# A change to a kernel

A Trainium2 kernel in Tile for eight cores. Each change is traced through the code before it is run; then its result is given, and at the end why.

## The inputs

From the reference program:

~~~python
D_MODEL = 1024
BATCH = 1
SEQ = 1024
DEPTH = 1
HEAD_DIM = 64
N_HEADS_MIX = 8
BRANCH_WIDTH = N_HEADS_MIX * HEAD_DIM
N_BRANCHES = 3
IDX_HEADS = 16
IDX_DIM = 64
TOPK_MAX = 256
Q_BLOCK = 128
D_FF = 4 * D_MODEL
LN_EPS = 1e-5
DEEPNORM_ALPHA = (2.0 * DEPTH) ** 0.25
DEEPNORM_BETA = (8.0 * DEPTH) ** -0.25
FORGET_BIAS_MEAN = 3.0
IN_SIZES = (
    BRANCH_WIDTH, BRANCH_WIDTH, BRANCH_WIDTH,
    IDX_HEADS * IDX_DIM, IDX_DIM, IDX_HEADS,
    BRANCH_WIDTH, BRANCH_WIDTH, BRANCH_WIDTH,
    N_HEADS_MIX,
    BRANCH_WIDTH, BRANCH_WIDTH, BRANCH_WIDTH,
    N_BRANCHES * D_MODEL,
)
V_SECTIONS = (2, 8, 12)
IN_COLS = sum(IN_SIZES)
kernel_name = 'hybrid_dsa_fox_stickbreak_gated_deepnorm'
_drawn_inputs = setup_float32
def setup_float32(seed: int = 0) -> dict:
    key = jax.random.key(0)
    ks = jax.random.split(key, 12)
    x = jax.random.normal(ks[0], (BATCH, SEQ, D_MODEL), jnp.float32)
    sec_keys = jax.random.split(ks[1], len(IN_SIZES))
    secs = []
    for i, size in enumerate(IN_SIZES):
        sc = D_MODEL ** -0.5 * (DEEPNORM_BETA if i in V_SECTIONS else 1.0)
        secs.append(jax.random.normal(sec_keys[i], (DEPTH, D_MODEL, size), jnp.float32) * sc)
    w_in = jnp.concatenate(secs, axis=-1)
    b_forget = FORGET_BIAS_MEAN + 0.5 * jax.random.normal(ks[2], (DEPTH, N_HEADS_MIX), jnp.float32)
    w_branch = jax.random.normal(ks[3], (DEPTH, N_BRANCHES, BRANCH_WIDTH, D_MODEL), jnp.float32) * (BRANCH_WIDTH ** -0.5 * DEEPNORM_BETA)
    w_out = jax.random.normal(ks[4], (DEPTH, D_MODEL, D_MODEL), jnp.float32) * (D_MODEL ** -0.5 * DEEPNORM_BETA)
    ln1_g = 1.0 + 0.05 * jax.random.normal(ks[5], (DEPTH, D_MODEL), jnp.float32)
    ln1_b = 0.02 * jax.random.normal(ks[6], (DEPTH, D_MODEL), jnp.float32)
    w_ff1 = jax.random.normal(ks[7], (DEPTH, D_MODEL, D_FF), jnp.float32) * (D_MODEL ** -0.5 * DEEPNORM_BETA)
    w_ff2 = jax.random.normal(ks[8], (DEPTH, D_FF, D_MODEL), jnp.float32) * (D_FF ** -0.5 * DEEPNORM_BETA)
    ln2_g = 1.0 + 0.05 * jax.random.normal(ks[9], (DEPTH, D_MODEL), jnp.float32)
    ln2_b = 0.02 * jax.random.normal(ks[10], (DEPTH, D_MODEL), jnp.float32)
    return {'x': x, 'w_in': w_in, 'b_forget': b_forget, 'w_branch': w_branch, 'w_out': w_out,
            'ln1_g': ln1_g, 'ln1_b': ln1_b, 'w_ff1': w_ff1, 'w_ff2': w_ff2,
            'ln2_g': ln2_g, 'ln2_b': ln2_b}
def setup_float32(seed=0):
    import zlib
    import numpy as np
    out = dict(_drawn_inputs(seed))
    spreads = {}
    factors = {'b_forget': 64.0, 'ln1_b': 2.736, 'ln2_b': 2.924}
    for name, (base, spread) in spreads.items():
        noise = np.random.default_rng([zlib.crc32(name.encode()), seed]).standard_normal(out[name].shape)
        drawn = base * np.exp(spread * noise) if base else spread * noise
        out[name] = __import__('jax').numpy.asarray(drawn.astype(out[name].dtype))
    for name, factor in factors.items():
        out[name] = (out[name] * factor).astype(out[name].dtype)
    return out
def setup_inputs():
    return {k: jnp.asarray(v).astype(jnp.bfloat16) for k, v in setup_float32(0).items()}
~~~

## The kernel

This version passes the check below. Parts that the changes do not touch are left out, as marked.

~~~python
import concourse.bass as bass
from concourse import mybir
BF = mybir.dt.bfloat16
F32 = mybir.dt.float32
ACT = mybir.ActivationFunctionType
ALU = mybir.AluOpType
AX = mybir.AxisListType
NEG = -1.0e30
ALPHA = 2.0 ** 0.25
EPS = 1e-5
N_BIS = 13
GROUPS = [list(range(8))]
def input_shard_spec():
    return {}
def kernel(tc, ins, outs):
# ... lines 16 to 18 left out
    w_in = ins["w_in"][0]
    w_branch = ins["w_branch"][0]
    pid = nc.partition_id()
    SYNC = mybir.DependencyInfo(mybir.DependencyClass.Sync, mybir.DependencyReason.DATA)
    dsp = bass.ds
    def wait_for(later, earlier):
        tc.add_manual_dep(later.ins, earlier.ins.name, SYNC, reason="prefetch order")
    from contextlib import ExitStack
    with ExitStack() as ctx:
        sb = ctx.enter_context(tc.sbuf_pool(name="sb", bufs=1))
        ps = ctx.enter_context(tc.psum_pool(name="ps", bufs=1))
        def T(name, shape, dt=BF, tag=None, bufs=1):
            return sb.tile(list(shape), dt, name=name, tag=tag or name, bufs=bufs)
        def big(name):
            return ps.tile([128, 1024], F32, name=name, tag="pbig", bufs=2)
        def bigb(name):
            return ps.tile([128, 1024], BF, name=name, tag="psm", bufs=4)
        def sm(name, shape=(128, 512)):
            return ps.tile(list(shape), F32, name=name, tag="psm", bufs=4)
        def kslice(w, lo, n):
            return w[:, lo : lo + n].rearrange("(t p) c -> p t c", p=128)
        def headcols(base, n=64):
            return w_in[:, dsp(pid * n + base, n)].rearrange("(t p) c -> p t c", p=128)
        def exchange(dst, src, stream, gather=False):
            with tc.collective(replica_groups=GROUPS, shared_outs=[dst], sems=1, stream=stream) as cc:
                (recv,) = cc.sems
                if gather:
                    inc = cc.remote_dma_broadcast_einops(dst, src, remote_sem=recv, repeat="R p f -> S p R f")
# ... lines 47 to 83 stand in the diff
        nc.vector.memset(caus[:, 897:1024], 0.0)
        select(caus[:, 896:1024], ALU.is_ge, NEG, 0, [[-1, 128]], 1)
        ngD = T("ngD", [128, 128])
        nc.vector.tensor_copy(out=ngD[:], in_=caus[:, 896:1024])
# ... lines 88 to 151 stand in the diff
            p = big(name)
            for n in range(2):
                for d in range(8):
# ... lines 155 to 228 stand in the diff
        mid = T("mid", [128, N_BIS + 1], F32)
# ... lines 230 to 237 stand in the diff
                                           in1=caus[:, dsp(896 - pid * 128, 1024)], op0=ALU.subtract, op1=ALU.add)
            nc.vector.tensor_reduce(out=st[:, 1:2], in_=sc[:], axis=AX.X, op=ALU.max)
            nc.vector.tensor_scalar(out=steps[:], in0=powt[:], scalar1=st[:, 1:2], scalar2=None, op0=ALU.mult)
            nc.vector.tensor_copy(out=mid[:, 0:1], in_=steps[:, 0:1])
            for j in range(N_BIS):
                nc.vector.tensor_scalar(out=junk[:], in0=sc[:], scalar1=mid[:, j : j + 1], scalar2=None, op0=ALU.is_ge,
                                        op1=ALU.add, accum_out=cnt[:, j : j + 1])
                nc.vector.tensor_scalar(out=st[:, 4:5], in0=cnt[:, j : j + 1], scalar1=255.5,
                                        scalar2=steps[:, j : j + 1], op0=ALU.is_ge, op1=ALU.mult)
                nc.vector.scalar_tensor_tensor(out=mid[:, j + 1 : j + 2], in0=st[:, 4:5], scalar=mid[:, j : j + 1],
# ... lines 248 to 254 stand in the diff
            nc.vector.scalar_tensor_tensor(out=cl[:], in0=cnt[:], scalar=255.5, in1=cnt[:], op0=ALU.is_lt, op1=ALU.mult)
            nc.vector.max(out=v8[:], in_=vv[:])
            nc.vector.tensor_reduce(out=st[:, 7:8], in_=cl[:], axis=AX.X, op=ALU.max)
            nc.vector.tensor_scalar(out=st[:, 8:9], in0=st[:, 7:8], scalar1=-1.0, scalar2=256.0, op0=ALU.mult,
                                    op1=ALU.add)
            nc.vector.tensor_scalar(out=st[:, 9:10], in0=st[:, 8:9], scalar1=8.0, scalar2=None, op0=ALU.min)
            nc.vector.scalar_tensor_tensor(out=oh[:], in0=io8[:], scalar=st[:, 9:10], in1=v8[:], op0=ALU.is_equal,
                                           op1=ALU.mult, accum_out=st[:, 10:11])
# ... lines 263 to 289 stand in the diff
            pT = sm("pT", (8, 128))
            nc.tensor.transpose(pT[0:n], src, identf[:])
            hi = T("hi" + nm, [128, 128], tag="hi")
            lo = T("lo" + nm, [128, 128], tag="lo")
            nc.vector.tensor_copy(out=hi[64 : 64 + n], in_=pT[0:n])
            nc.vector.tensor_copy(out=hi[96 : 96 + n], in_=pT[0:n])
            nc.vector.tensor_tensor(out=lo[96 : 96 + n], in0=pT[0:n], in1=hi[96 : 96 + n], op=ALU.subtract)
            for p0, s_ in ((64, hi), (96, lo)):
                nc.vector.tensor_tensor(out=dst[p0 : p0 + n, c0 : c0 + 128 * n].rearrange("p (a b) -> p a b", a=n),
                                        in0=s_[p0 : p0 + n].unsqueeze(1).to_broadcast([n, n, 128]),
                                        in1=blk[p0 : p0 + n, 0:n].unsqueeze(2).to_broadcast([n, n, 128]), op=ALU.mult)
        def max_pass(Q, K, masks, neg, rs):
            for r in rs:
                w = 128 * (r + 1)
                p = big("pmx") if w > 512 else sm("pmx1")
                for lo in range(0, w, 512):
                    hi = min(w, lo + 512)
                    nc.tensor.matmul(p[:, lo:hi], lhsT=Q[:, r * 128 : r * 128 + 128], rhs=K[:, lo:hi], start=True,
                                     stop=False, skip_group_check=True)
                    masks(p, r, lo, hi)
                nc.vector.tensor_reduce(out=neg[:, r : r + 1], in_=p[:, 0:w], axis=AX.X, op=ALU.max, negate=True)
        def softmax_av(Q, K, mask, bias, v, dst, c, nm):
            po = sm("po" + nm)
            nk = 4 * c + 4
            for kt in range(nk):
                q0 = max(0, kt - 4 * c) * 128
                pz = sm("pz" + nm)
                nc.tensor.matmul(pz[:, q0:512], lhsT=K[:, kt * 128 : kt * 128 + 128],
                                 rhs=Q[:, 512 * c + q0 : 512 * c + 512], start=True, stop=False, skip_group_check=True)
                mask(pz, c, kt, q0)
                pf = T("pf", [128, 512], tag="pf", bufs=4)
                if bias is None:
                    nc.scalar.activation(out=pf[:, q0:512], in_=pz[:, q0:512], func=ACT.Exp)
                else:
# ... lines 324 to 371 stand in the diff
            nc.gpsimd.tensor_tensor(out=pre[:, t : t + 1], in0=pre[:, t - 1 : t], in1=sp[:, t - 1 : t], op=ALU.add)
        pc = sm("pc", (128, 8))
# ... lines 374 to 414 stand in the diff
                if not last:
                    nc.tensor.matmul(pz[:, lq0:512], lhsT=nones[:], rhs=ls[:, lq0:512], start=False, stop=True,
# ... lines 417 to 424 stand in the diff
                    else:
                        nls = T("nls", [128, 512], tag="nls", bufs=2)
                        if q0 < lq0:
# ... lines 428 to 436 stand in the diff
                                           in1=p[:, n * 512 : n * 512 + 512].rearrange("p (a b) -> p a b", a=4),
                                           op0=ALU.add, op1=ALU.mult)
        mg = [T("mg%d" % j, [128, 1024], tag="rl", bufs=4) for j in range(3)]
        pf_, ps_ = big("puf"), big("pus")
        for n in range(2):
            for h in range(8):
                for o, p in ((0, pf_), (1, ps_)):
                    nc.tensor.matmul(p[:, n * 512 : n * 512 + 512], lhsT=OFSr[64 * o : 64 * o + 64, h],
                                     rhs=wbfs[64 * o : 64 * o + 64, h, n * 512 : n * 512 + 512], start=h == 0, stop=h == 7)
            gated(pf_, 1, n, mg[1])
            gated(ps_, 2, n, mg[2])
            nc.gpsimd.tensor_tensor(out=mg[1][:, n * 512 : n * 512 + 512], in0=mg[1][:, n * 512 : n * 512 + 512],
                                    in1=mg[2][:, n * 512 : n * 512 + 512], op=ALU.add)
        lng = []
        for nm, tg in (("ln1_g", "KF1"), ("ln1_b", "KF2"), ("ln2_g", "QS"), ("ln2_b", "KS")):
            t_ = T(nm, [128, 1024], tag=tg)
# ... lines 453 to 467 stand in the diff
                nc.tensor.matmul(pua[:, n * 512 : n * 512 + 512], lhsT=OA2[:, j],
                                 rhs=wba[:, j, n * 512 : n * 512 + 512], start=j == 0, stop=j == 3)
            gated(pua, 0, n, mg[0])
            nc.vector.tensor_tensor(out=mg[0][:, n * 512 : n * 512 + 512], in0=mg[0][:, n * 512 : n * 512 + 512],
                                    in1=mg[1][:, n * 512 : n * 512 + 512], op=ALU.add)
        mT = T("mT", [128, 8, 128], tag="B2")
        py = big("py")
        for n in range(2):
# ... lines 476 to 482 stand in the diff
            for n in range(2):
                nc.tensor.matmul(py[:, n * 512 : n * 512 + 512], lhsT=mT[:, d], rhs=wo[:, d, n * 512 : n * 512 + 512],
                                 start=d == 0, stop=d == 7)
        def stats(r, nm):
            bs = T("bs" + nm, [128, 2, 6], F32)
            for n in range(2):
# ... lines 489 to 499 stand in the diff
                                           op1=ALU.add)
        mv = stats(r1, "1")
        xn = T("xn", [128, 1024], tag="rl", bufs=4)
        x1b = T("x1b", [128, 1024], tag="A2")
        x1T = T("x1T", [128, 8, 128], tag="QF")
        for n in range(2):
            cs = slice(n * 512, n * 512 + 512)
            nc.vector.tensor_scalar(out=xn[:, cs], in0=r1[:, cs], scalar1=mv[:, 0:1], scalar2=mv[:, 3:4],
                                    op0=ALU.subtract, op1=ALU.mult)
            nc.vector.tensor_tensor(out=xn[:, cs], in0=xn[:, cs], in1=lng[0][:, cs], op=ALU.mult)
            nc.vector.tensor_tensor(out=x1b[:, cs], in0=xn[:, cs], in1=lng[1][:, cs], op=ALU.add)
# ... lines 511 to 517 stand in the diff
            ph = sm("ph")
            for j in range(4):
                f = 4 * g + j
                for d in range(8):
                    nc.tensor.matmul(ph[:, j * 128 : j * 128 + 128],
                                     lhsT=w1[f // 8][:, d, (f % 8) * 128 : (f % 8) * 128 + 128],
                                     rhs=x1T[:, d], start=d == 0, stop=d == 7)
            hr = T("hr", [128, 512], tag="pf", bufs=4)
# ... lines 526 to 538 left out
        mv = stats(r2, "2")
# ... lines 540 to 550 left out
~~~

## The check

Each version is built for the chip and then run in the instruction-level simulator with its race detector on. The run must end, and the outputs must be finite and agree with the reference within bounds. A version can fail by a data race, a semaphore race, a deadlock, NaN or inf, wrong values, a read of memory that it has not written, or a refusal by the build. The simulator fills memory that was never written with NaN and refuses most reads of bytes that still belong to an earlier tile. Tile gives a tile its slot at its first write; tiles of one tag take their slots in the order in which the code first writes them, while other ready work may be reordered; a deadlock over slots is found when the kernel is built.

## Change 1, to the kernel above

~~~diff
--- before.py
+++ after.py
@@ -47,37 +47,41 @@
                 else:
                     inc = cc.remote_dma_broadcast_einops(dst, src, remote_sem=recv, rearrange="R p S f -> S p R f")
                 cc.wait_inc(recv, inc, acquire=[dst])
-        nc.scalar.preload_act_table_set("natural_log_exp_and_others")
-        wsm = T("wsm", [128, 8, 1248], tag="S2")
-        WQI, WKI, WQK, WV, WG = 0, 128, 256, 640, 856
-        WQIs = [0]
-        nc.sync.dma_start(out=wsm[:, :, WQI : WQI + 128], in_=headcols(1536, 128))
+        nc.scalar.preload_act_table_set("softplus")
+        wsm = T("wsm", [128, 8, 1112], tag="S3")
+        WKI, WQK, WV, WG = 0, 128, 512, 728
+        xown = T("xown", [128, 1024])
+        nc.sync.dma_start(out=xown[:], in_=x[dsp(pid * 128, 128), :])
+        wqi = T("wqi", [128, 8, 1024], tag="S1")
+        for j in range(4):
+            nc.sync.dma_start(out=wqi[:, :, 256 * j : 256 * j + 256], in_=kslice(w_in, 1536 + 256 * j, 256))
+        nc.sync.dma_start(out=wsm[:, :, WV + 200 : WV + 216], in_=kslice(w_in, 2624, 16))
         nc.sync.dma_start(out=wsm[:, :, WKI : WKI + 64], in_=kslice(w_in, 2560, 64))
-        xs = []
+        xs = T("xs", [128, 8, 1024], tag="S4")
         for t in range(8):
-            xt_ = T("xt_", [128, 1024], tag="rl", bufs=4)
-            nc.sync.dma_start(out=xt_[:], in_=x[t * 128 : (t + 1) * 128])
-            xs.append(xt_)
+            nc.sync.dma_start(out=xs[:, t], in_=x[t * 128 : (t + 1) * 128])
+        for j, base in ((0, 0), (1, 512)):
+            nc.sync.dma_start(out=wsm[:, :, WQK + 64 * j : WQK + 64 * j + 64], in_=headcols(base))
         nc.sync.dma_start(out=wsm[:, :, WV + 192 : WV + 200], in_=kslice(w_in, 4176, 8))
-        nc.sync.dma_start(out=wsm[:, :, WV + 200 : WV + 216], in_=kslice(w_in, 2624, 16))
         for j, base in enumerate((1024, 3664, 5208)):
             nc.sync.dma_start(out=wsm[:, :, WV + 64 * j : WV + 64 * j + 64], in_=headcols(base))
-        for j, base in enumerate((0, 512, 2640, 3152, 4184, 4696)):
+        for j, base in ((4, 4184), (5, 4696), (2, 2640), (3, 3152)):
             nc.sync.dma_start(out=wsm[:, :, WQK + 64 * j : WQK + 64 * j + 64], in_=headcols(base))
         for j in range(3):
             nc.sync.dma_start(out=wsm[:, :, WG + 128 * j : WG + 128 * j + 128], in_=headcols(5720 + 1024 * j, 128))
         bfb = T("bfb", [128, 8])
         nc.sync.dma_start(out=bfb[:], in_=ins["b_forget"][0].partition_broadcast(128))
-        xown = T("xown", [128, 1024])
-        nc.sync.dma_start(out=xown[:], in_=x[dsp(pid * 128, 128), :])
-        ident = T("ident", [128, 128])
+        ident4 = T("ident4", [128, 4, 128])
+        ident = ident4[:, 0]
         identf = T("identf", [128, 128], F32)
         def select(t_, op, fill, base, pattern, mult):
             nc.gpsimd.affine_select(out=t_, in_=t_, compare_op=op, fill=fill, base=base, pattern=pattern,
                                     channel_multiplier=mult)
         nc.vector.memset(identf[:], 1.0)
         select(identf[:], ALU.is_equal, 0.0, 0, [[-1, 128]], 1)
-        nc.vector.tensor_copy(out=ident[:], in_=identf[:])
+        nc.vector.tensor_copy(out=ident4[:, 0], in_=identf[:])
+        for j in range(1, 4):
+            nc.gpsimd.tensor_copy(out=ident4[:, j], in_=identf[:])
         caus = T("caus", [128, 1920], tag="H4")
         nc.vector.memset(caus[:, 0:897], 0.0)
         nc.vector.memset(caus[:, 1024:1920], NEG)
@@ -88,64 +92,68 @@
         io8 = T("io8", [128, 8], F32)
         powt = T("powt", [128, N_BIS + 1], F32)
         for j in range(8):
-            nc.vector.memset(io8[:, j : j + 1], float(j + 1))
+            nc.gpsimd.memset(io8[:, j : j + 1], float(j + 1))
         for j in range(N_BIS + 1):
-            nc.vector.memset(powt[:, j : j + 1], 2.0 ** -(j + 1))
+            nc.gpsimd.memset(powt[:, j : j + 1], 2.0 ** -(j + 1))
         ngT = T("ngT", [128, 128])
         ngTs = T("ngTs", [128, 128])
-        nc.vector.memset(ngT[:], 0.0)
-        nc.vector.memset(ngTs[:], 0.0)
+        nc.gpsimd.memset(ngT[:], 0.0)
+        nc.gpsimd.memset(ngTs[:], 0.0)
         select(ngT[:], ALU.is_ge, NEG, 0, [[1, 128]], -1)
         select(ngTs[:], ALU.is_gt, NEG, 0, [[1, 128]], -1)
         ntri = T("ntri", [128, 128])
-        nc.vector.memset(ntri[:], -1.0)
+        nc.gpsimd.memset(ntri[:], -1.0)
         select(ntri[:], ALU.is_ge, 0.0, 0, [[-1, 128]], 1)
         utri = T("utri", [128, 128], F32)
-        nc.vector.memset(utri[:], 1.0)
+        nc.gpsimd.memset(utri[:], 1.0)
         select(utri[:], ALU.is_ge, 0.0, 0, [[1, 128]], -1)
         onesf = T("onesf", [128, 128], F32)
-        nc.vector.memset(onesf[:], 1.0)
+        nc.gpsimd.memset(onesf[:], 1.0)
         nones = T("nones", [128, 128])
-        nc.vector.memset(nones[:], -1.0)
+        nc.gpsimd.memset(nones[:], -1.0)
         blk = T("blk", [128, 8])
         for p0 in (64, 96):
-            nc.vector.memset(blk[p0 : p0 + 8], 1.0)
+            nc.gpsimd.memset(blk[p0 : p0 + 8], 1.0)
             select(blk[p0 : p0 + 8], ALU.is_equal, 0.0, 0, [[-1, 8]], 1)
         slt = T("slt", [2, 8], F32)
         for h in range(8):
-            nc.vector.memset(slt[:, h : h + 1], 2.0 ** -(h + 1))
+            nc.gpsimd.memset(slt[:, h : h + 1], 2.0 ** -(h + 1))
         slc = T("slc", [2, 1], F32)
         nc.vector.tensor_copy(out=slc[:], in_=slt[:, dsp(pid, 1)])
-        kq = T("kq", [2, 2, 1024], tag="F4")
+        kq = T("kq", [2, 2, 1024], tag="S6")
         kp = T("kp", [1, 1024], F32, tag="E4")
         nc.gpsimd.iota(kp[:], pattern=[[8, 128], [0, 8]], base=0, channel_multiplier=0,
                        allow_small_or_imprecise_dtypes=True)
         nc.vector.tensor_copy(out=kq[0:1, 0], in_=kp[:])
-        kp2 = T("kp2", [1, 1024], F32, tag="r1")
+        kp2 = T("kp2", [1, 1024], F32, tag="F4")
         nc.gpsimd.iota(kp2[:], pattern=[[0, 128], [1, 8]], base=0, channel_multiplier=0,
                        allow_small_or_imprecise_dtypes=True)
-        kpb = T("kpb", [1, 1024], tag="D2")
+        kpb = T("kpb", [1, 1024], tag="nmo")
         nc.vector.tensor_copy(out=kpb[:], in_=kp2[:])
-        on2 = T("on2", [2, 1024], tag="D2b")
-        nc.vector.memset(on2[:], 1.0)
+        on2 = T("on2", [2, 1024], tag="S7")
+        nc.gpsimd.memset(on2[:], 1.0)
         nc.vector.tensor_scalar(out=kq[0:2, 1], in0=on2[:], scalar1=slc[:, 0:1], scalar2=None, op0=ALU.mult)
         def aug(name):
             t_ = T(name, [128, 1024])
-            nc.vector.memset(t_[64:128], 0.0)
+            nc.gpsimd.memset(t_[64:128], 0.0)
             return t_
         QF, KF1, KF2, QA, KA, QS, KS = [aug(n) for n in ("QF", "KF1", "KF2", "QA", "KA", "QS", "KS")]
         for t_, n in ((QF, 8), (KF2, 4), (KA, 4)):
-            nc.vector.memset(t_[64 : 64 + n], 1.0)
-            nc.vector.memset(t_[96 : 96 + n], 1.0)
+            nc.gpsimd.memset(t_[64 : 64 + n], 1.0)
+            nc.gpsimd.memset(t_[96 : 96 + n], 1.0)
         nc.sync.dma_start(out=KA[80:81, :], in_=kq[0:1, 0])
         nc.sync.dma_start(out=KA[81:82, :], in_=kpb[0:1])
         nc.sync.dma_start(out=QA[80:82, :], in_=kq[0:2, 1])
-        xT = T("xT", [128, 8, 1024], tag="S1")
-        nc.gpsimd.tensor_copy(out=wsm[:, :, WKI + 64 : WKI + 128], in_=wsm[:, :, WKI : WKI + 64])
-        for t in range(8):
+        xoT = T("xoT", [128, 8, 128], tag="B2")
+        pt = bigb("pto")
+        for d in range(8):
+            nc.tensor.transpose(pt[:, d * 128 : d * 128 + 128], xown[:, d * 128 : d * 128 + 128], ident)
+        nc.vector.tensor_copy(out=xoT[:].rearrange("p a b -> p (a b)"), in_=pt[:])
+        xT = T("xT", [128, 8, 1024], tag="S2")
+        def xpose(t):
             pt = bigb("pt")
             for d in range(8):
-                nc.tensor.transpose(pt[:, d * 128 : d * 128 + 128], xs[t][:, d * 128 : d * 128 + 128], ident[:])
+                nc.tensor.transpose(pt[:, d * 128 : d * 128 + 128], xs[:, t, d * 128 : d * 128 + 128], ident)
             eng = nc.vector.tensor_copy if t % 2 else nc.scalar.copy
             eng(out=xT[:, :, t * 128 : t * 128 + 128], in_=pt[:].rearrange("p (d s) -> p d s", d=8))
         def proj(col, m, name):
@@ -155,74 +163,51 @@
                     nc.tensor.matmul(p[0:m, n * 512 : n * 512 + 512], lhsT=wsm[:, d, col : col + m],
                                      rhs=xT[:, d, n * 512 : n * 512 + 512], start=d == 0, stop=d == 7)
             return p
-        qis = T("qis", [128, 8, 128], tag="A2")
-        pq = proj(WQI, 128, "pqi")
-        nc.scalar.copy(out=qis[:, 0:4].rearrange("p a b -> p (a b)"), in_=pq[:, 0:512])
-        nc.vector.tensor_copy(out=qis[:, 4:8].rearrange("p a b -> p (a b)"), in_=pq[:, 512:1024])
-        qiT = T("qiT", [128, 8, 128], tag="B2")
-        exchange(qiT[:], qis[:], "idx")
-        kiT = T("kiT", [128, 1024], tag="C2")
-        pk = proj(WKI, 128, "pki")
-        nc.vector.tensor_copy(out=kiT[:, 0:512], in_=pk[:, 0:512])
-        nc.scalar.copy(out=kiT[:, 512:1024], in_=pk[:, 512:1024])
+        qiT = T("qiT", [128, 8, 128], tag="A2")
+        for g in range(2):
+            pq = sm("pqi")
+            for j in range(4):
+                hp = 4 * g + j
+                for d in range(8):
+                    nc.tensor.matmul(pq[:, j * 128 : j * 128 + 128], lhsT=wqi[:, d, hp * 128 : hp * 128 + 128],
+                                     rhs=xoT[:, d], start=d == 0, stop=d == 7)
+            nc.scalar.copy(out=qiT[:, 4 * g : 4 * g + 4].rearrange("p a b -> p (a b)"), in_=pq[:])
         pw = sm("pw", (128, 16))
         for d in range(8):
-            nc.tensor.matmul(pw[:], lhsT=xT[:, d, dsp(pid * 128, 128)], rhs=wsm[:, d, WV + 200 : WV + 216],
-                             start=d == 0, stop=d == 7)
+            nc.tensor.matmul(pw[:], lhsT=xoT[:, d], rhs=wsm[:, d, WV + 200 : WV + 216], start=d == 0, stop=d == 7)
         wi = T("wi", [128, 16], F32)
         nc.vector.tensor_copy(out=wi[:], in_=pw[:])
         dg = T("dg", [128, 16, 128], tag="E4")
         for h in range(16):
-            nc.vector.tensor_scalar(out=dg[:, h], in0=ident[:], scalar1=wi[:, h : h + 1], scalar2=None, op0=ALU.mult)
-        va = T("va", [128, 8, 128])
-        vf = T("vf", [128, 8, 128])
-        vs = T("vs", [128, 8, 128])
-        nc.gpsimd.memset(va[:, :, 64:128], 1.0)
-        nc.gpsimd.memset(vf[:, :, 64:128], 1.0)
-        nc.gpsimd.memset(vs[:, :, 0:64], 0.0)
-        fw = T("fw", [128, 8, 8], F32)
-        def vproj(t):
-            pv = sm("pv")
-            for d in range(8):
-                nc.tensor.matmul(pv[:, 0:200], lhsT=xT[:, d, t * 128 : t * 128 + 128], rhs=wsm[:, d, WV : WV + 200],
-                                 start=d == 0, stop=d == 7)
-            nc.vector.tensor_copy(out=fw[:, t], in_=pv[:, 192:200])
-            nc.scalar.copy(out=va[:, t, 0:64], in_=pv[:, 0:64])
-            nc.scalar.copy(out=vf[:, t, 0:64], in_=pv[:, 64:128])
-            nc.scalar.copy(out=vs[:, t, 64:128], in_=pv[:, 128:192])
-        for t in range(4):
-            vproj(t)
+            nc.vector.tensor_scalar(out=dg[:, h], in0=ident, scalar1=wi[:, h : h + 1], scalar2=None, op0=ALU.mult)
+        nc.vector.tensor_copy(out=wsm[:, :, WKI + 64 : WKI + 128], in_=wsm[:, :, WKI : WKI + 64])
+        kiT = T("kiT", [128, 1024], tag="C2")
         psc = big("psc")
         first_dot = None
-        for hp in range(8):
-            rls = [T("rl", [128, 1024], tag="rl", bufs=4) for _ in range(2)]
-            for n in range(2):
+        for n in range(2):
+            ns = slice(n * 512, n * 512 + 512)
+            for t in range(4 * n, 4 * n + 4):
+                xpose(t)
+            pk = sm("pki")
+            for d in range(8):
+                nc.tensor.matmul(pk[:], lhsT=wsm[:, d, WKI : WKI + 128], rhs=xT[:, d, ns], start=d == 0, stop=d == 7)
+            (nc.vector.tensor_copy if n else nc.scalar.copy)(out=kiT[:, ns], in_=pk[:])
+            for hp in range(8):
+                rl = T("rl", [128, 2, 512], tag="rl", bufs=4)
                 for o in range(2):
                     pd = sm("pd")
-                    mm = nc.tensor.matmul(pd[:], lhsT=qiT[64 * o : 64 * o + 64, hp],
-                                          rhs=kiT[64 * o : 64 * o + 64, n * 512 : n * 512 + 512], start=True, stop=True)
+                    mm = nc.tensor.matmul(pd[:], lhsT=qiT[64 * o : 64 * o + 64, hp], rhs=kiT[64 * o : 64 * o + 64, ns],
+                                          start=True, stop=True)
                     first_dot = first_dot or mm
-                    dst = rls[o][:, n * 512 : n * 512 + 512]
-                    if o or (hp % 4 == 3 and n):
-                        nc.scalar.activation(out=dst, in_=pd[:], func=ACT.Relu)
+                    if o or hp % 4 == 3:
+                        nc.scalar.activation(out=rl[:, o], in_=pd[:], func=ACT.Relu)
                     else:
-                        nc.vector.tensor_scalar(out=dst, in0=pd[:], scalar1=0.0, scalar2=None, op0=ALU.max)
-            for o in range(2):
-                for n in range(2):
+                        nc.vector.tensor_scalar(out=rl[:, o], in0=pd[:], scalar1=0.0, scalar2=None, op0=ALU.max)
+                for o in range(2):
                     h = 2 * hp + o
-                    nc.tensor.matmul(psc[:, n * 512 : n * 512 + 512], lhsT=dg[:, h], rhs=rls[o][:, n * 512 : n * 512 + 512],
-                                     start=h == 0, stop=h == 15)
-        wbfs = T("wbfs", [128, 8, 1024], tag="S4")
-        wo = T("wo", [128, 8, 1024], tag="S5")
-        for j, wt in ((1, wbfs[0:64]), (2, wbfs[64:128])):
-            wait_for(nc.sync.dma_start(out=wt, in_=w_branch[j].rearrange("(h p) c -> p h c", p=64)), first_dot)
-        nc.sync.dma_start(out=wo[:], in_=ins["w_out"][0].rearrange("(t p) c -> p t c", p=128))
-        w1 = []
-        for j, tg in enumerate(("S6", "S7")):
-            w1.append(T("w1_%d" % j, [128, 8, 1024], tag=tg))
-            nc.sync.dma_start(out=w1[j][:], in_=kslice(ins["w_ff1"][0], j * 1024, 1024))
+                    nc.tensor.matmul(psc[:, ns], lhsT=dg[:, h], rhs=rl[:, o], start=h == 0, stop=h == 15)
         sc = T("sc", [128, 1024], F32, tag="F4")
-        junk = T("junk", [128, 1024], tag="D2")
+        junk = T("junk", [128, 1024], tag="rl", bufs=4)
         st = T("st", [128, 16], F32)
         cnt = T("cnt", [128, N_BIS], F32)
         cl = T("cl", [128, N_BIS], F32)
@@ -230,8 +215,7 @@
         steps = T("steps", [128, N_BIS + 1], F32)
         v8 = T("v8", [128, 8], F32)
         oh = T("oh", [128, 8], F32)
-        nmo = T("nmo", [128, 1024], tag="D2b")
-        NM = T("NM", [128, 8, 1024], tag="S3")
+        nmo = T("nmo", [128, 1024], tag="nmo")
         with tc.high_priority():
             nc.vector.tensor_reduce(out=st[:, 0:1], in_=psc[:], axis=AX.X, op=ALU.min)
             nc.vector.scalar_tensor_tensor(out=sc[:], in0=psc[:], scalar=st[:, 0:1],
@@ -248,7 +232,7 @@
                                                in1=steps[:, j + 1 : j + 2], op0=ALU.add, op1=ALU.subtract)
             lastm, lasts = mid[:, N_BIS : N_BIS + 1], steps[:, N_BIS : N_BIS + 1]
             nc.vector.tensor_tensor(out=st[:, 6:7], in0=lastm, in1=lasts, op=ALU.add)
-            vv = T("vv", [128, 1024], F32, tag="r1")
+            vv = T("vv", [128, 1024], F32, tag="H4")
             nc.vector.scalar_tensor_tensor(out=vv[:], in0=sc[:], scalar=st[:, 6:7], in1=sc[:], op0=ALU.is_lt,
                                            op1=ALU.mult)
             nc.vector.tensor_tensor(out=st[:, 5:6], in0=lastm, in1=lasts, op=ALU.subtract)
@@ -263,27 +247,44 @@
             nc.vector.tensor_tensor(out=st[:, 11:12], in0=st[:, 10:11], in1=st[:, 5:6], op=ALU.max)
             nc.vector.tensor_scalar(out=nmo[:], in0=sc[:], scalar1=st[:, 11:12], scalar2=NEG, op0=ALU.is_lt,
                                     op1=ALU.mult)
-            exchange(NM[:], nmo[:], "idx", gather=True)
-        for t in range(4, 8):
-            vproj(t)
+        vall = T("vall", [128, 3, 8, 128])
+        nc.gpsimd.memset(vall[:, 0:2, :, 64:128], 1.0)
+        va, vf, vs = [vall[:, j] for j in range(3)]
+        fw = T("fw", [128, 8, 8], F32)
+        def vproj(t):
+            pv = sm("pv")
+            for d in range(8):
+                nc.tensor.matmul(pv[:, 0:200], lhsT=xT[:, d, t * 128 : t * 128 + 128], rhs=wsm[:, d, WV : WV + 200],
+                                 start=d == 0, stop=d == 7)
+            nc.scalar.copy(out=fw[:, t], in_=pv[:, 192:200])
+            nc.scalar.copy(out=vall[:, :, t, 0:64], in_=pv[:, 0:192].rearrange("p (a b) -> p a b", a=3))
         def headqk(j, qt, kts):
             p = proj(WQK + 128 * j, 128, "pqk")
             for n in range(2):
                 nc.scalar.activation(out=qt[0:64, n * 512 : n * 512 + 512], in_=p[0:64, n * 512 : n * 512 + 512],
                                      func=ACT.Copy, scale=0.125)
-            nc.vector.tensor_copy(out=kts[0][0:64], in_=p[64:128])
+            nc.scalar.copy(out=kts[0][0:64], in_=p[64:128])
             for kt_ in kts[1:]:
                 nc.gpsimd.tensor_copy(out=kt_[0:64], in_=kts[0][0:64])
         headqk(0, QA, (KA,))
+        QAo = T("QAo", [128, 8, 128], tag="B2")
+        KAall = T("KAall", [128, 8, 1024], tag="S1")
+        VAall = T("VAall", [128, 8, 1024], tag="S4")
+        exchange(QAo[:], QA[:].rearrange("p (a b) -> p a b", a=8), "idx")
+        exchange(KAall[:], KA[:], "idx", gather=True)
+        for t in range(8):
+            vproj(t)
+        exchange(VAall[:], va.rearrange("p a b -> p (a b)"), "idx", gather=True)
         gs = T("gs", [128, 8, 384], tag="W8")
         gt = T("gt", [128, 8, 384])
+        tick = []
         def gates():
-            last = None
             for t in range(8):
                 pg = sm("pg")
                 for d in range(8):
-                    nc.tensor.matmul(pg[:, 0:384], lhsT=xT[:, d, t * 128 : t * 128 + 128],
-                                     rhs=wsm[:, d, WG : WG + 384], start=d == 0, stop=d == 7)
+                    mm = nc.tensor.matmul(pg[:, 0:384], lhsT=xT[:, d, t * 128 : t * 128 + 128],
+                                          rhs=wsm[:, d, WG : WG + 384], start=d == 0, stop=d == 7)
+                    tick.append(mm)
                 nc.scalar.activation(out=gs[:, t], in_=pg[:, 0:384], func=ACT.Tanh, scale=0.5)
             exchange(gt[:], gs[:], "gate")
         def rows(src, dst, n, c0, nm):
@@ -324,48 +325,30 @@
                     nc.scalar.activation(out=pf[:, q0:512], in_=pz[:, q0:512], func=ACT.Exp, bias=bias[:, kt : kt + 1])
                 nc.tensor.matmul(po[:, q0:512], lhsT=v[:, kt], rhs=pf[:, q0:512], start=kt == 0, stop=kt == nk - 1,
                                  skip_group_check=True)
-            rc = T("rc", [64, 512], F32, tag="zc", bufs=2)
+            rc = T("rc", [64, 512], F32, tag="rc")
             nc.vector.reciprocal(out=rc[:], in_=po[64:128])
             nc.vector.tensor_tensor(out=dst[0:64, 4 * c : 4 * c + 4].rearrange("p a b -> p (a b)"), in0=po[0:64],
                                     in1=rc[:], op=ALU.mult)
-        OA = T("OA", [128, 8, 128], tag="C2")
-        OAr = T("OAr", [128, 8, 128], tag="D2")
-        def dsa_mask(p, r, lo, hi):
-            nc.tensor.matmul(p[:, lo:hi], lhsT=ident[:], rhs=NM[:, r, lo:hi], start=False, stop=True,
-                             skip_group_check=True)
-        def dsa_maskT(pz, c, kt, q0):
-            for j in range(q0 // 128, 4):
-                nc.tensor.matmul(pz[:, j * 128 : j * 128 + 128], lhsT=NM[:, 4 * c + j, kt * 128 : kt * 128 + 128],
-                                 rhs=ident[:], start=False, stop=j == 3, skip_group_check=True)
-        with tc.high_priority():
-            na = T("na", [128, 8], F32)
-            for c in range(2):
-                max_pass(QA, KA, dsa_mask, na, range(4 * c, 4 * c + 4))
-                rows(na[:, 4 * c : 4 * c + 4], QA, 4, 512 * c, "a")
-            for c in range(2):
-                softmax_av(QA, KA, dsa_maskT, None, va, OA, c, "a")
-                nc.gpsimd.tensor_copy(out=OA[64:128, 4 * c : 4 * c + 4], in_=OA[0:64, 4 * c : 4 * c + 4])
-            exchange(OAr[:], OA[:], "idx")
-        gates()
-        headqk(1, QF, (KF1, KF2))
+        lps = T("lps", [128, 12, 512], tag="S5")
+        def stick_z(c, kt, q0):
+            pz = sm("pzs")
+            nc.tensor.matmul(pz[:, q0:512], lhsT=KS[:, kt * 128 : kt * 128 + 128],
+                             rhs=QS[:, 512 * c + q0 : 512 * c + 512], start=True, stop=False, skip_group_check=True)
+            if kt >= 4 * c:
+                nc.tensor.matmul(pz[:, q0 : q0 + 128], lhsT=ident, rhs=ngTs[:], start=False, stop=True,
+                                 skip_group_check=True)
+            return pz
         headqk(2, QS, (KS,))
-        wba = T("wba", [128, 4, 1024], tag="W8")
-        nc.sync.dma_start(out=wba[:], in_=w_branch[0].rearrange("(h p) c -> p h c", p=128))
-        w1.append(T("w1_2", [128, 8, 1024], tag="S1"))
-        w1.append(T("w1_3", [128, 8, 1024], tag="S2"))
-        for j in (2, 3):
-            nc.sync.dma_start(out=w1[j][:], in_=kslice(ins["w_ff1"][0], j * 1024, 1024))
+        for c in range(2):
+            for kt in reversed(range(4 * c + 4)):
+                q0 = max(0, kt - 4 * c) * 128
+                pz = stick_z(c, kt, q0)
+                nc.scalar.activation(out=lps[:, 4 * c + kt, q0:512], in_=pz[:, q0:512], func=ACT.Softplus)
         fb = T("fb", [128, 8, 8], F32)
-        nc.vector.tensor_tensor(out=fb[:], in0=fw[:], in1=bfb[:].unsqueeze(1).to_broadcast([128, 8, 8]), op=ALU.add)
-        fu = T("fu", [128, 8], F32)
-        nc.vector.tensor_scalar(out=fu[:], in0=fb[:, :, dsp(pid, 1)].rearrange("p t o -> p (t o)"), scalar1=-1.0,
-                                scalar2=None, op0=ALU.mult)
-        fe = T("fe", [128, 8], F32)
-        nc.vector.tensor_scalar(out=fe[:], in0=fu[:], scalar1=40.0, scalar2=None, op0=ALU.min)
-        nc.scalar.activation(out=fe[:], in_=fe[:], func=ACT.Exp)
-        nc.scalar.activation(out=fe[:], in_=fe[:], func=ACT.Ln, bias=1.0)
+        nc.gpsimd.tensor_tensor(out=fb[:], in0=fw[:], in1=bfb[:].unsqueeze(1).to_broadcast([128, 8, 8]), op=ALU.add)
         sp = T("sp", [128, 8], F32)
-        nc.vector.tensor_tensor(out=sp[:], in0=fe[:], in1=fu[:], op=ALU.max)
+        nc.scalar.activation(out=sp[:], in_=fb[:, :, dsp(pid, 1)].rearrange("p t o -> p (t o)"), func=ACT.Softplus,
+                             scale=-1.0)
         pre = T("pre", [128, 8], F32)
         nc.gpsimd.memset(pre[:, 0:1], 0.0)
         for t in range(1, 8):
@@ -374,41 +357,19 @@
         nc.tensor.matmul(pc[:], lhsT=utri[:], rhs=sp[:], start=True, stop=False)
         nc.tensor.matmul(pc[:], lhsT=onesf[:], rhs=pre[:], start=False, stop=True)
         negc = T("negc", [128, 8], F32)
-        nc.vector.tensor_copy(out=negc[:], in_=pc[:])
+        nc.scalar.copy(out=negc[:], in_=pc[:])
+        gates()
+        headqk(1, QF, (KF1, KF2))
         rows(negc[:], KF1, 8, 0, "c")
-        def fox_mask(p, r, lo, hi):
-            if hi == 128 * (r + 1):
-                nc.tensor.matmul(p[:, hi - 128 : hi], lhsT=ident[:], rhs=ngD[:], start=False, stop=True,
-                                 skip_group_check=True)
-        def fox_maskT(pz, c, kt, q0):
-            if kt >= 4 * c:
-                nc.tensor.matmul(pz[:, q0 : q0 + 128], lhsT=ident[:], rhs=ngT[:], start=False, stop=True,
-                                 skip_group_check=True)
-        nf = T("nf", [128, 8], F32)
-        OFS = T("OFS", [128, 8, 128], tag="A2")
-        for c in range(2):
-            max_pass(QF, KF1, fox_mask, nf, range(4 * c, 4 * c + 4))
-            rows(nf[:, 4 * c : 4 * c + 4], QF, 4, 512 * c, "f")
-        for c in range(2):
-            softmax_av(QF, KF2, fox_maskT, negc, vf, OFS, c, "f")
+        OFS = T("OFS", [128, 8, 128], tag="C2")
         for c in range(2):
             po = sm("pos")
             nk = 4 * c + 4
             ls = None
             for kt in reversed(range(nk)):
                 q0 = max(0, kt - 4 * c) * 128
-                pz = sm("pzs")
-                nc.tensor.matmul(pz[:, q0:512], lhsT=KS[:, kt * 128 : kt * 128 + 128],
-                                 rhs=QS[:, 512 * c + q0 : 512 * c + 512], start=True, stop=False, skip_group_check=True)
-                if kt >= 4 * c:
-                    nc.tensor.matmul(pz[:, q0 : q0 + 128], lhsT=ident[:], rhs=ngTs[:], start=False, stop=False,
-                                     skip_group_check=True)
-                zc = T("zc", [128, 512], F32, tag="zc", bufs=2)
-                nc.vector.tensor_scalar(out=zc[:, q0:512], in0=pz[:, q0:512], scalar1=40.0, scalar2=None, op0=ALU.min)
-                nc.scalar.activation(out=zc[:, q0:512], in_=zc[:, q0:512], func=ACT.Exp)
-                nc.scalar.activation(out=zc[:, q0:512], in_=zc[:, q0:512], func=ACT.Ln, bias=1.0)
-                lp = T("lp", [128, 512], tag="lp", bufs=3)
-                nc.vector.tensor_tensor(out=lp[:, q0:512], in0=pz[:, q0:512], in1=zc[:, q0:512], op=ALU.max)
+                lp = lps[:, 4 * c + kt]
+                pz = stick_z(c, kt, q0)
                 last = ls is None
                 nc.tensor.matmul(pz[:, q0:512], lhsT=ntri[:], rhs=lp[:, q0:512], start=False, stop=last,
                                  skip_group_check=True)
@@ -417,8 +378,8 @@
                                      skip_group_check=True)
                 as_ = T("as_", [128, 512], tag="pf", bufs=4)
                 nc.scalar.activation(out=as_[:, q0:512], in_=pz[:, q0:512], func=ACT.Exp)
-                nc.tensor.matmul(po[:, q0:512], lhsT=vs[:, kt], rhs=as_[:, q0:512], start=kt == nk - 1,
-                                 stop=kt == 0, skip_group_check=True)
+                tick.append(nc.tensor.matmul(po[0:64, q0:512], lhsT=vs[:, kt, 0:64], rhs=as_[:, q0:512],
+                                             start=kt == nk - 1, stop=kt == 0, skip_group_check=True))
                 if kt:
                     if last:
                         nls = lp
@@ -428,9 +389,84 @@
                             nc.gpsimd.tensor_copy(out=nls[:, q0:lq0], in_=lp[:, q0:lq0])
                         nc.gpsimd.tensor_tensor(out=nls[:, lq0:512], in0=ls[:, lq0:512], in1=lp[:, lq0:512], op=ALU.add)
                     ls, lq0 = nls, q0
-            nc.scalar.copy(out=OFS[64:128, 4 * c : 4 * c + 4].rearrange("p a b -> p (a b)"), in_=po[64:128])
-        OFSr = T("OFSr", [128, 8, 128], tag="B2")
+            nc.scalar.copy(out=OFS[64:128, 4 * c : 4 * c + 4].rearrange("p a b -> p (a b)"), in_=po[0:64])
+        def fox_mask(p, r, lo, hi):
+            if hi == 128 * (r + 1):
+                nc.tensor.matmul(p[:, hi - 128 : hi], lhsT=ident, rhs=ngD[:], start=False, stop=True,
+                                 skip_group_check=True)
+        def fox_maskT(pz, c, kt, q0):
+            if kt >= 4 * c:
+                nc.tensor.matmul(pz[:, q0 : q0 + 128], lhsT=ident, rhs=ngT[:], start=False, stop=True,
+                                 skip_group_check=True)
+        nf = T("nf", [128, 8], F32)
+        for c in range(2):
+            max_pass(QF, KF1, fox_mask, nf, range(4 * c, 4 * c + 4))
+            rows(nf[:, 4 * c : 4 * c + 4], QF, 4, 512 * c, "f")
+        for c in range(2):
+            softmax_av(QF, KF2, fox_maskT, negc, vf, OFS, c, "f")
+        OFSr = T("OFSr", [128, 8, 128], tag="A2")
         exchange(OFSr[:], OFS[:], "fs")
+        OA2 = T("OA2", [128, 4, 128], tag="nls", bufs=2)
+        QAf = QAo[:].rearrange("p a b -> p (a b)")
+        na = T("na", [128, 8], F32)
+        with tc.high_priority():
+            for g in range(2):
+                for h in range(4 * g, 4 * g + 4):
+                    p = big("pmx")
+                    for n in range(2):
+                        ns = slice(n * 512, n * 512 + 512)
+                        nc.tensor.matmul(p[:, ns], lhsT=QAo[:, h], rhs=KAall[:, h, ns], start=True, stop=False)
+                        tick.append(nc.tensor.matmul(p[:, ns], lhsT=ident, rhs=nmo[:, ns], start=False, stop=True))
+                    nc.vector.tensor_reduce(out=na[:, h : h + 1], in_=p[:], axis=AX.X, op=ALU.max, negate=True)
+                rows(na[:, 4 * g : 4 * g + 4], QAf, 4, 512 * g, "a")
+            for g in range(2):
+                po = sm("poa")
+                for kt in range(8):
+                    ks = slice(kt * 128, kt * 128 + 128)
+                    pz = sm("pza")
+                    nc.tensor.matmul(pz[:], lhsT=nmo[:, ks], rhs=ident4[:].rearrange("p a b -> p (a b)"), start=True,
+                                     stop=False, skip_group_check=True)
+                    for j in range(4):
+                        nc.tensor.matmul(pz[:, j * 128 : j * 128 + 128], lhsT=KAall[:, 4 * g + j, ks],
+                                         rhs=QAo[:, 4 * g + j], start=False, stop=j == 3, skip_group_check=True)
+                    pf = T("pf", [128, 512], tag="pf", bufs=4)
+                    nc.scalar.activation(out=pf[:], in_=pz[:], func=ACT.Exp)
+                    for j in range(4):
+                        nc.tensor.matmul(po[:, j * 128 : j * 128 + 128], lhsT=VAall[:, 4 * g + j, ks],
+                                         rhs=pf[:, j * 128 : j * 128 + 128], start=kt == 0 and j == 0,
+                                         stop=kt == 7 and j == 3, skip_group_check=True)
+                rc = T("rc", [64, 512], F32, tag="rc")
+                nc.vector.reciprocal(out=rc[:], in_=po[64:128])
+                pov = po[0:64].rearrange("p (j o q) -> p j o q", j=2, o=2)
+                rcv = rc[:].rearrange("p (j o q) -> p j o q", j=2, o=2)
+                for o in range(2):
+                    nc.vector.tensor_tensor(out=OA2[64 * o : 64 * o + 64, 2 * g : 2 * g + 2], in0=pov[:, :, o],
+                                            in1=rcv[:, :, o], op=ALU.mult)
+        ntick = [0]
+        def fetch(dst, src, at=None):
+            i = nc.sync.dma_start(out=dst, in_=src)
+            wait_for(i, tick[min(at, len(tick) - 1)] if at is not None else first_dot)
+        w1 = [T("w1_%d" % j, [128, 8, 1024], tag=tg) for j, tg in enumerate(("S7", "S8", "S4", "S2"))]
+        w1s = ins["w_ff1"][0].rearrange("(t p) c -> p t c", p=128)
+        wo = T("wo", [128, 8, 1024], tag="S6")
+        wos = ins["w_out"][0].rearrange("(t p) c -> p t c", p=128)
+        for q in range(4):
+            fetch(wo[:, 2 * q : 2 * q + 2], wos[:, 2 * q : 2 * q + 2], 8 * q)
+        for j in range(2):
+            for q in range(4):
+                fetch(w1[j][:, 2 * q : 2 * q + 2], w1s[:, 2 * q : 2 * q + 2, 1024 * j : 1024 * j + 1024], 32 + 16 * j + 4 * q)
+        wbfs = T("wbfs", [128, 8, 1024], tag="S5")
+        for j, p0 in ((1, 0), (2, 64)):
+            for q in range(2):
+                nc.sync.dma_start(out=wbfs[p0 : p0 + 64, 4 * q : 4 * q + 4],
+                                  in_=w_branch[j].rearrange("(h p) c -> p h c", p=64)[:, 4 * q : 4 * q + 4])
+        wba = T("wba", [128, 4, 1024], tag="W8")
+        for q in range(2):
+            nc.sync.dma_start(out=wba[:, 2 * q : 2 * q + 2],
+                              in_=w_branch[0].rearrange("(h p) c -> p h c", p=128)[:, 2 * q : 2 * q + 2])
+        for j in (3, 2):
+            for q in range(4):
+                nc.sync.dma_start(out=w1[j][:, 2 * q : 2 * q + 2], in_=w1s[:, 2 * q : 2 * q + 2, 1024 * j : 1024 * j + 1024])
         def gated(p, br, n, dst):
             nc.vector.scalar_tensor_tensor(out=dst[:, n * 512 : n * 512 + 512].rearrange("p (a b) -> p a b", a=4),
                                            in0=gt[:, 4 * n : 4 * n + 4, br * 128 : br * 128 + 128], scalar=1.0,
@@ -453,15 +489,11 @@
             nc.sync.dma_start(out=t_[:], in_=ins[nm][0].partition_broadcast(128))
             lng.append(t_)
         w2 = []
-        for j, tg in enumerate(("S4", "S3", "S5", "S6")):
+        for j, tg in enumerate(("S3", "S1", "S5", "S6")):
             w2.append(T("w2_%d" % j, [128, 8, 1024], tag=tg))
             src = ins["w_ff2"][0][j * 1024 : (j + 1) * 1024].rearrange("(t p) c -> p t c", p=128)
             for hlf in range(2):
                 nc.sync.dma_start(out=w2[j][:, 4 * hlf : 4 * hlf + 4], in_=src[:, 4 * hlf : 4 * hlf + 4])
-        OA2 = T("OA2", [128, 4, 128], tag="lp", bufs=3)
-        OAv = OAr[:].rearrange("p (j o) s -> p j o s", o=2)
-        nc.vector.tensor_copy(out=OA2[0:64], in_=OAv[0:64, :, 0])
-        nc.vector.tensor_copy(out=OA2[64:128], in_=OAv[64:128, :, 1])
         pua = big("pua")
         for n in range(2):
             for j in range(4):
@@ -476,7 +508,7 @@
             pt = ps.tile([128, 512], BF, name="ptm", tag="psm", bufs=4)
             for d in range(4):
                 nc.tensor.transpose(pt[:, d * 128 : d * 128 + 128], mg[0][:, (4 * n + d) * 128 : (4 * n + d) * 128 + 128],
-                                    ident[:])
+                                    ident)
             nc.scalar.activation(out=mT[:, 4 * n : 4 * n + 4].rearrange("p a b -> p (a b)"), in_=pt[:], func=ACT.Copy,
                                  scale=0.5)
         for d in range(8):
@@ -489,11 +521,9 @@
                 nc.vector.bn_stats(out=bs[:, n], in_=r[:, n * 512 : n * 512 + 512])
             mv = T("mv" + nm, [128, 4], F32)
             nc.vector.bn_aggr(out=mv[:, 0:2], in_=bs[:])
-            nc.vector.tensor_scalar(out=mv[:, 2:3], in0=mv[:, 1:2], scalar1=EPS, scalar2=None, op0=ALU.add)
-            nc.scalar.activation(out=mv[:, 2:3], in_=mv[:, 2:3], func=ACT.Ln)
-            nc.scalar.activation(out=mv[:, 3:4], in_=mv[:, 2:3], func=ACT.Exp, scale=-0.5)
+            nc.gpsimd.tensor_scalar(out=mv[:, 3:4], in0=mv[:, 1:2], scalar1=EPS, scalar2=-0.5, op0=ALU.add, op1=ALU.pow)
             return mv
-        r1 = T("r1", [128, 1024], F32)
+        r1 = T("r1", [128, 1024], F32, tag="F4")
         for n in range(2):
             cs = slice(n * 512, n * 512 + 512)
             nc.vector.scalar_tensor_tensor(out=r1[:, cs], in0=xown[:, cs], scalar=ALPHA, in1=py[:, cs], op0=ALU.mult,
@@ -511,7 +541,7 @@
             pt = ps.tile([128, 512], BF, name="ptx", tag="psm", bufs=4)
             for d in range(4):
                 nc.tensor.transpose(pt[:, d * 128 : d * 128 + 128], x1b[:, (4 * n + d) * 128 : (4 * n + d) * 128 + 128],
-                                    ident[:])
+                                    ident)
             nc.scalar.copy(out=x1T[:, 4 * n : 4 * n + 4].rearrange("p a b -> p (a b)"), in_=pt[:])
         hT = T("hT", [128, 32, 128], tag="W8")
         for g in range(8):
~~~

### Trace

1. Hunks in order.
 - Preload set becomes `"softplus"`. `wsm` shrinks to 1112 columns on S3. `wqi` is new on S1, `xs` is one tile on S4, and `xown` loads early.
 - `ident` becomes `ident4[:, 0]`. Constant memsets move to GpSimd. `kq`, `kp2`, `kpb`, `on2` change tags.
 - Each core computes `qiT` for its own 128 queries from `xoT`, with no exchange. Scoring runs with n outermost.
 - `junk`, `nmo`, `vv` change tags, and `NM` disappears.
 - `vall` replaces three value tiles. Q, K, V are exchanged into `QAo` (B2), `KAall` (S1), `VAall` (S4).
 - Stick softplus is stored in `lps` (S5). DSA attention runs over all heads for own queries, into `OA2` (tag nls).
 - Weight fetches are tied to `tick`. `w2` tags change. `stats` uses GpSimd pow. `r1` moves to F4.

2. `wsm` layout. Are the offsets disjoint and all written? WKI is 0..128, WQK 128..512 (6×64), WV 512..728 (216), WG 728..1112 (3×128). The WQK loads cover j = 0,1 and then 4,5,2,3. WV is covered by 3×64, 192..200 and 200..216. WKI+64 is filled by `nc.vector.tensor_copy` before the `pki` matmuls. All 1112 columns have writers.

3. Index queries. For hp=0, `wqi[:, d, 0:128]` holds w_in columns 1536..1663, heads 0 and 1; hp=7 ends at 2559. Each output is [128, 128] in one 128-column piece of a 2 KiB bank. Does each j's `start=d == 0` harm earlier pieces? The Trainium skill's PSUM page says a first matmul clears bits over the bank, not data. Pieces j<3 are finished by then, so their data stay. `xoT` is own x transposed, written from `pto`; `pw` uses it as well.

4. Scoring loop. With n=0, `xpose(0..3)` fills xT columns 0..511, and `pk` reads only `ns`. The last trip is n=1, hp=7, o=1, h=15. `psc[:, ns]` is a whole bank per n, so its 16-matmul group is alone there. `rl` is [128, 2, 512], 2 KiB in four slots, and both halves are written before the `dg` matmuls.

5. Tag reuse near the selection. `vv` takes H4 from `caus`: its last reader is the `sc` instruction, and `ngD` was copied earlier; `sc` precedes `vv`. `nmo` takes the slot of `kpb`, whose only reader is the DMA into KA. `junk` takes one of the four rl slots; later mg[1], mg[2], mg[0] and `xn` need four, and `junk` ends after the bisection. No cycle appears.

6. Does the Q exchange carry the right bytes? `QA[:].rearrange("p (a b) -> p a b", a=8)` makes block S the queries of core S, and `R p S f -> S p R f` puts head R at `QAo[:, R]`. Rows 64..127 were zeroed by `aug`, and rows 80 and 81 came from DMA; both precede the exchange. KA carries ones at 64..67 and 96..99 and keys at 80..81. `KAall` and `VAall` are gathered as `[p, R, f]`. `va` is `vall[:, 0]`, contiguous 1024, with columns 64..127 set to 1.0 and 0..63 from `vproj`.

7. DSA pass. Max: `QAo[:, h]` against `KAall[:, h, ns]`, plus `ident` × `nmo[:, ns]`, two matmuls per bank. `rows(na[:, 4g:4g+4], QAf, 4, 512g, "a")` puts −max of head 4g+a on row a for block a only; KA's four ones rows pick it up for both g. Those writes follow the max matmuls that read the same tile, a WAR hazard that Tile tracks.
 Transposed scores: `nmo[:, ks]` as lhsT with `ident4` as [128, 512] opens the whole bank, then four head matmuls add. All of `ident4` is written (j=0 by Vector, 1..3 by GpSimd).

8. `po` there: `start=kt == 0 and j == 0`. Do columns 128..511 start clean? The first start clears the bits of the whole bank; j=1..3 at kt=0 find clear bits and overwrite, and kt=1..7 add. This is the idiom the PSUM page allows for disjoint columns.
 Output: head 4g+2j+o goes to `OA2[64o:64o+64, 2g+j]`, which matches `w_branch[0]` in chunks of 128. `tensor_tensor` has one PSUM and one SBUF input, so neither the PSUM input limit nor the SBUF quadrant hazard applies.

9. Stick. `lps` index 4c+kt covers 0..3 and 4..11, 12 entries. Written and read ranges are both `q0:512`. `nls` copies `q0:lq0` first, so no unwritten column is read. For kt<4c the first pass reads `pz` after a matmul with `stop=False`; the PSUM page gives the last flag no effect, and `skip_group_check=True` is set. `vs[:, kt, 0:64]` writes `po[0:64]`, copied to OFS rows 64..127. The missing memset of vall[:, 2, :, 64:128] is harmless because nothing reads those columns.

10. Is dropping the clamp at 40 safe? `Softplus` now gets z directly, with −1e30 on masked entries, whose limit is 0. The forget argument is about −192 with spread 32, also near 0. The Trainium skill does not say what Softplus gives for such values; no overflow follows from these sizes.

11. `tick`: gates append 64, stick 12, DSA 16. The largest index asked is 32+16+12 = 60, a gate matmul. The gate matmuls read xT and wsm only, so the sync queue likely does not block them.
 Later DMAs: wbfs waits for lps, wba for gs, w1[3] for xT, w1[2] for VAall; none of those readers needs a later load. w2 on S3, S1, S5, S6 waits for wsm, KAall, wbfs and wo, whose consumers have their data queued before.

12. PSUM: pbig 2×2 banks plus psm 4×1 gives 8. In stick and DSA one `po` is held with three slots free; `rows` needs one.

13. SBUF in bytes, 32-byte rounding. S1..S8: 7×16384+17792 = 132480. `xown`, `bfb`, `ident4`, `identf`: 3616 → 136096. H4 4096 → 140192. Small constants 2496 → 142688. E4, F4, `nmo`: 10240 → 152928. Seven aug tiles 14336 → 167264. A2, B2, C2, `wi`: 6208 → 173472. rl 8192 → 181664. Selection scalars 384 → 182048. `vall`, `fw`: 6400 → 188448. W8, `gt`: 14336 → 202784. hi, lo, pf: 4608 → 207392. `rc`, `fb`, five small: 2464 → 209856. nls and stats 2240 → 212096. The limit is about 208 KiB, leaving roughly 700. Tiles in lines 526 to 538 and 540 to 550 are unseen; one under a tag not listed here would matter.

14. Legality. GpSimd touches no PSUM in the new lines: `fb`, memsets and `mv` are SBUF. Vector and Scalar start at partitions 0 or 64, and in `rows` Vector also at 96. The pow on GpSimd and the dynamic slice on ScalarE have no stated prohibition; the Trainium skill does not say either way. `mv[:, 2:3]` has no printed reader left.

15. Weighing. No fault was met in the printed lines. The remaining doubt is the roughly 700 bytes with unseen tiles, then Softplus and pow in the builder. The riskiest new access is the rewrite of `QAo` by `rows` between two matmul passes over it, closed by the blk-shaped write and KA's ones rows. The forecast is a pass.

Verdict before the run: it passes the check (chance of passing: 77 in 100).

### Result

The version was refused by the build.

~~~text
AssertionError: tensor_scalar on nc.gpsimd: op0=add and op1=pow must each be one of bypass, add, subtract, mult, max, min, is_equal, is_gt, is_ge, is_le, is_lt, the Pool engine's TENSOR_SCALAR op set (neuron-cc: NCC_IXCG966 "Instruction engine check failed (Pool)"; a bit-vector op pair is a Vector-engine-only form there, NCC_IBIR766). not_equal and the bit-vector ops run on nc.vector.tensor_scalar; divide, pow, mod and abs_max on neither engine's tensor_scalar
~~~

## Trying a fix

The assertion names `op0=add` and `op1=pow` in a `tensor_scalar` on `nc.gpsimd`. The change puts exactly that pair in `stats`, where one instruction forms `mv[:, 3:4]` as (`mv[:, 1:2]` + `EPS`) to the power -0.5. The Pool list in the message holds `add` but not `pow`, and the message adds that `pow` runs on neither engine's `tensor_scalar`, so moving the line to `nc.vector` cures nothing. Step 14 took the absence of a stated prohibition for permission. `stats` serves both `r1` and `r2`, so one place covers both. A repair can supply the reciprocal square root without `pow`: add `EPS` on Vector, then Ln and Exp with scale -0.5 on ScalarE. That is the passing kernel's own arithmetic, and `mv` still has the spare column 2. No other printed line uses `pow`.

~~~diff
--- before.py
+++ after.py
@@ -522,5 +522,7 @@
             mv = T("mv" + nm, [128, 4], F32)
             nc.vector.bn_aggr(out=mv[:, 0:2], in_=bs[:])
-            nc.gpsimd.tensor_scalar(out=mv[:, 3:4], in0=mv[:, 1:2], scalar1=EPS, scalar2=-0.5, op0=ALU.add, op1=ALU.pow)
+            nc.vector.tensor_scalar(out=mv[:, 2:3], in0=mv[:, 1:2], scalar1=EPS, scalar2=None, op0=ALU.add)
+            nc.scalar.activation(out=mv[:, 2:3], in_=mv[:, 2:3], func=ACT.Ln)
+            nc.scalar.activation(out=mv[:, 3:4], in_=mv[:, 2:3], func=ACT.Exp, scale=-0.5)
             return mv
         r1 = T("r1", [128, 1024], F32, tag="F4")
~~~

The three lines passed before the change, write columns 2 and 3 of a tile that already has four, and add no tile, so step 13's roughly 700 spare bytes stand. The new risk is Ln beside Softplus: another table set must be loaded after the preload of "softplus". Tracing had reached `stats`, so earlier printed calls were accepted, but slot allocation, the race check and the values of Softplus are untested and may hide a second fault. A pass is more likely than not. Chance of passing: 71 in 100.

The patched version passed the check.

The pass confirms that no `pow` is needed and that no second fault was hidden for the check; the patched version was not run on a chip. The patch cures the refusal and gives up the single-instruction form on `nc.gpsimd`. The forecast's "another table set must be loaded" is unproven: no printed line shows which functions the "softplus" set holds. No other printed place needs mending.

## Why change 1 failed

What decides is the list of ops that the build's message gives for this instruction form on the Pool engine; the Vector engine's form is closed to the same op. The first call, `mv = stats(r1, "1")`, already issues the refused instruction, so the build stops there. Before the change `stats` was protected because it reached the root through `ACT.Ln` and `ACT.Exp` on `nc.scalar`, after a plain add on `nc.vector`.

On a chip. The build refuses this version, so no program exists and nothing reaches a chip.

The trace in hindsight. Step 14 reached the right instruction but closed it with "have no stated prohibition". Step 15 then kept pow only as a remaining doubt.

The printed code gave a warning: the diff removes a three-instruction form and puts `op1=ALU.pow` on `nc.gpsimd`, while every other `tensor_scalar` visible in the printed code uses ops such as `mult`, `add`, `min`, `max`, `is_ge`, `subtract` and runs on `nc.vector`. So both the op and the engine were without precedent there, though the exact list is printed only in the message.

Step 7 says KA's "four ones rows pick it up"; KA carries ones on eight rows, 64 to 67 and 96 to 99, as step 6 says, and `rows` writes a hi part and a lo part to match.

To carry over. When a change moves arithmetic to `nc.gpsimd.tensor_scalar`, check both `op0` and `op1` against the Pool engine's list for that instruction; `pow` is not on it, and moving the line to `nc.vector.tensor_scalar` does not help. By the message the same holds for `divide`, `mod` and `abs_max`, while `not_equal` and the bit-vector ops do run on `nc.vector.tensor_scalar`.
